# A change to a kernel

A Trainium2 kernel in Tile. Each change is traced through the code before it is run; then its result is given, and at the end why.

## The inputs

From the reference program:

~~~python
D_MODEL = 2048
BATCH = 1
SEQ = 256
DEPTH = 2
N_A_LAYERS = (DEPTH + 1) // 2
N_B_LAYERS = DEPTH - N_A_LAYERS
RET_HEADS = 8
RET_DK = D_MODEL // RET_HEADS
RET_DV = 2 * RET_DK
RET_VDIM = RET_HEADS * RET_DV
RET_CHUNK = 128
ROPE_BASE = 10000.0
GN_EPS = 1e-5
ATT_HEADS = 16
ATT_DH = D_MODEL // ATT_HEADS
MOBA_BLOCK = 256
MOBA_TOPK = 3
MOBA_QCHUNK = 16
REL_BUCKETS = 32
REL_MAX_DIST = 1024
D_FF = 4 * D_MODEL
PLE_DIM = 256
RMS_EPS = 1e-6
NEG_INF = -1e30
kernel_name = "yoco_retention_moba_hybrid"
_drawn_inputs = setup_inputs
def setup_inputs(seed: int = 0) -> dict:
    key = jax.random.key(seed)
    ks = jax.random.split(key, 20)
    f32 = jnp.float32
    def normal(k, shape, fan_in):
        return jax.random.normal(k, shape, f32) * (fan_in ** -0.5)
    def gain(k, shape):
        return 1.0 + 0.02 * jax.random.normal(k, shape, f32)
    ret_cols = 2 * D_MODEL + 2 * RET_VDIM
    return {
        "x": jax.random.normal(ks[0], (BATCH, SEQ, D_MODEL), f32),
        "p": jax.random.normal(ks[1], (DEPTH, BATCH, SEQ, PLE_DIM), f32),
        "ret_norm_g": gain(ks[2], (N_A_LAYERS, D_MODEL)),
        "ret_w_in": normal(ks[3], (N_A_LAYERS, D_MODEL, ret_cols), D_MODEL),
        "ret_w_out": normal(ks[4], (N_A_LAYERS, RET_VDIM, D_MODEL), RET_VDIM),
        "kv_norm_g": gain(ks[5], (D_MODEL,)),
        "w_kv": normal(ks[6], (D_MODEL, 2 * D_MODEL), D_MODEL),
        "att_norm_g": gain(ks[7], (N_B_LAYERS, D_MODEL)),
        "att_w_q": normal(ks[8], (N_B_LAYERS, D_MODEL, D_MODEL), D_MODEL),
        "att_w_o": normal(ks[9], (N_B_LAYERS, D_MODEL, D_MODEL), D_MODEL),
        "rel_bias": 0.5 * jax.random.normal(ks[10], (REL_BUCKETS, ATT_HEADS), f32),
        "mlp_norm_g": gain(ks[11], (DEPTH, D_MODEL)),
        "mlp_w_up": normal(ks[12], (DEPTH, D_MODEL, D_FF), D_MODEL),
        "mlp_w_down": normal(ks[13], (DEPTH, D_FF, D_MODEL), D_FF),
        "ple_norm_g": gain(ks[14], (DEPTH, D_MODEL)),
        "ple_w_up": normal(ks[15], (DEPTH, PLE_DIM, D_MODEL), PLE_DIM),
        "ple_w_gate": normal(ks[16], (DEPTH, D_MODEL, D_MODEL), D_MODEL),
        "final_norm_g": gain(ks[17], (D_MODEL,)),
    }
def setup_inputs(seed=0):
    import zlib
    import numpy as np
    out = dict(_drawn_inputs(seed))
    spreads = {}
    factors = {'kv_norm_g': 8.0,
     'att_norm_g': 8.0,
     'mlp_norm_g': 2.77,
     'ple_norm_g': 42.32,
     'final_norm_g': 8.08}
    for name, (base, spread) in spreads.items():
        noise = np.random.default_rng([zlib.crc32(name.encode()), seed]).standard_normal(out[name].shape)
        drawn = base * np.exp(spread * noise) if base else spread * noise
        out[name] = __import__('jax').numpy.asarray(drawn.astype(out[name].dtype))
    for name, factor in factors.items():
        out[name] = (out[name] * factor).astype(out[name].dtype)
    return out
~~~

## The kernel

This version passes the check below. Parts that the changes do not touch are left out, as marked.

~~~python
import math
from itertools import zip_longest
import numpy as np
import concourse.bacc as bacc
import concourse.bass as bass
import concourse.tile as tile
from concourse import mybir
from concourse.bass_utils import run_bass_kernel_spmd
F32 = mybir.dt.float32
F32R = mybir.dt.float32r
I32 = mybir.dt.int32
AF = mybir.ActivationFunctionType
ALU = mybir.AluOpType
AX = mybir.AxisListType
P = 128
S = 256
D = 2048
KD = D // P
DEPTH = 2
RH, RDK, RDV = 8, 256, 512
RV = RH * RDV
AH, DH = 16, 128
GH = 4
FF = 4 * D
FH = FF // 2
PD = 256
RMS_EPS = 1e-6
GN_EPS = 1e-5
NEG = -1e30
UC = 1024
LEAD = 4
LOOK = 4
SOON = 3
HOLD = 4
WARM = 9
FILL = 5
BR = 32
UPLEAD = 6
FAST = (3, 5, 7, 9, 11, 13)
MLP_ORDER = range(16)
RET_FAST = range(10, 16)
RET_ORDER = (0, 1, 2, 10, 3, 11, 4, 12, 5, 13, 6, 14, 7, 15, 8, 9)
RAWS = 3
RING = 3
G_RET, G_MLP0, G_PLE0, G_KV, G_ATT, G_MLP1, G_PLE1, G_FIN = range(8)
def order_a(tiles, per, lead):
    out = [(n, u) for u in range(per) for n in range(lead)]
    return out + [(n, u) for n in range(lead, tiles) for u in range(per)]
def pack(units):
    u = units.reshape(-1, 2, P, UC).transpose(0, 2, 1, 3)
    return u
def cut_a(w, lead):
    k, n = w.shape
    per, tiles = k // UC, n // P
    u = w.reshape(per, 8, P, tiles, P).transpose(3, 0, 2, 1, 4)
    u = u.reshape(tiles, per, P, UC)
    return np.stack([u[a, b] for a, b in order_a(tiles, per, lead)])
def cut_b(w):
    k, n = w.shape
    u = w.reshape(k // 256, 2, P, n // 512, 512).transpose(3, 0, 2, 1, 4)
    return u.reshape(-1, P, UC)
def cut_s(w):
    u = w.reshape(-1, 2, P, 2, 512).transpose(0, 1, 3, 2, 4).reshape(-1, 4, P, 512)[:, [0, 3, 2, 1]]
    return u.reshape(-1, 2, 2, P, 512).transpose(0, 1, 3, 2, 4).reshape(-1, P, UC)
def cut_d(w):
    u = w.reshape(4, 4, P, 2, 2, P).transpose(0, 3, 2, 4, 1, 5)
    return u.reshape(-1, P, UC)
class Core:
    def __init__(self, nc, tc, pools, io):
        self.nc, self.tc, self.io = nc, tc, io
        self.cp, self.wp, self.sp, self.pp = pools
        self.units, self.slots, self.tasks = [], [], {}
        self.pairs, self.prep, self.loaded, self.spent = [], [], 0, 0
    def begin(self, src, pair):
        s = {"first": len(self.units), "pair": len(self.pairs)}
        self.pairs.append({"src": src, "pair": pair})
        self.slots.append(s)
        return s
    def unit(self, src, j, mm):
        i = len(self.units)
        if j % 2 == 0:
            self.begin(src, j // 2)
        s = self.slots[-1]
        if i > 1:
            self.prep.append((i - (SOON if i < 12 + SOON else LOOK), lambda: self.narrow(s, j % 2)))
        self.units.append(lambda: mm(s["h"][:, j % 2], s["l"][:, j % 2]))
        return i
    def at(self, i, fn):
        self.tasks.setdefault(i, []).append(fn)
    def load(self, p):
        t = p["raw"] = self.wp.tile([P, 2, UC], F32, name="raw", tag="raw", bufs=RAWS)
        self.nc.sync.dma_start(t, self.io[p["src"]][p["pair"]])
    def loads(self):
        while self.loaded < min(len(self.pairs), self.spent + RAWS):
            self.load(self.pairs[self.loaded])
            self.loaded += 1
    def operand(self, s):
        for n in "hl":
            s[n] = self.wp.tile([P, 2, UC], F32R, name=f"w{n}", tag=f"w{n}", bufs=RING)
    def narrow(self, s, u):
        raw = self.pairs[s["pair"]]["raw"]
        if u == 0:
            self.operand(s)
        self.split(s["h"][:, u], s["l"][:, u], raw[:, u])
        self.spent += u
    def wide(self, s, src, n):
        self.operand(s)
        h, l = (s[x].rearrange("p a b -> p (a b)")[:, :n] for x in "hl")
        self.split(h, l, src.rearrange("p a b -> p (a b)")[:, :n])
    def run(self):
        for fn in self.tasks.pop(-1, []):
            fn()
        self.prep.reverse()
        for i, mm in enumerate(self.units):
            self.loads()
            while self.prep and self.prep[-1][0] <= i:
                self.prep.pop()[1]()
                self.loads()
            mm()
            for fn in self.tasks.pop(i, []):
                fn()
        while self.tasks:
            for fn in self.tasks.pop(min(self.tasks)):
                fn()
    def steps(self, i, gen, each=1):
        if not next(gen, True):
            self.at(i + 1, lambda: self.more(i + 1, gen, each))
    def more(self, i, gen, each):
        for _ in range(each):
            if next(gen, True):
                return
        self.at(i + 1, lambda: self.more(i + 1, gen, each))
    def bank(self, name, tag="mm", bufs=4):
        return self.pp.tile([P, 512], F32, name=name, tag=tag, bufs=bufs)
    def aux(self, name):
        return self.bank(name, "aux", 2)
    def slot(self, name, shape=(P, 512), dt=F32):
        return self.sp.tile(list(shape), dt, name=name, tag="s")
    def small(self, name):
        return self.slot(name, (P, S))
    def mm_a(self, ps, wh, wl, rhs, first, last, turned=False):
        mm = self.nc.tensor.matmul
        cut = [slice(k * P, (k + 1) * P) for k in range(8)]
        for low in (True, False) if turned else (False, True):
            for k, c in enumerate(cut):
                end = last and k == 7 and low != turned
                if low:
                    mm(ps[:, S:], wl[:, c], rhs[k][:, :S], start=False, stop=end)
                else:
                    mm(ps, wh[:, c], rhs[k], start=first and k == 0, stop=end)
    def phase_a(self, name, src, base, tiles, per, lead, rhs, evac):
        banks = {}
        for j, (n, u) in enumerate(order_a(tiles, per, lead)):
            def mm(wh, wl, n=n, u=u):
                if u == 0:
                    banks[n] = self.bank(f"{name}{n}", *(("y", 2) if 4 <= n < lead else ()))
                self.mm_a(banks[n], wh, wl, [rhs(u * 8 + k) for k in range(8)], u == 0, u == per - 1, u % 2 == 1)
            i = self.unit(src, base + j, mm)
            if u == per - 1:
                self.at(i, lambda n=n, i=i: self.steps(i, evac(n, banks.pop(n))))
    def phase_d(self, name, src, rhs, evac):
        banks = {}
        for u in range(4):
            for v in range(2):
                def mm(wh, wl, u=u, v=v):
                    m = self.nc.tensor.matmul
                    for n in (2 * v, 2 * v + 1):
                        if u == 0:
                            banks[n] = self.bank(f"{name}{n}")
                        ps = banks[n]
                        for j in range(4):
                            c, x = slice((4 * (n % 2) + j) * P, (4 * (n % 2) + j + 1) * P), rhs(4 * u + j)
                            m(ps, wh[:, c], x, start=u + j == 0, stop=False)
                            m(ps[:, S:], wl[:, c], x[:, :S], start=False, stop=u == 3 and j == 3)
                            if u + v + n == 0 and j == 1:
                                self.idle(FILL)
                i = self.unit(src, 2 * u + v, mm)
                if u == 3:
                    for n in (2 * v, 2 * v + 1):
                        self.at(i, lambda n=n, i=i: self.steps(i, evac(n, banks.pop(n))))
    def mm_b(self, ps, wh, wl, x, t, j, first, last):
        mm = self.nc.tensor.matmul
        c, a, b = slice(j * 512, (j + 1) * 512), slice(t * P, (t + 1) * P), slice(S + t * P, S + (t + 1) * P)
        mm(ps, x[:, a], wh[:, c], start=first, stop=False)
        mm(ps, x[:, a], wl[:, c], start=False, stop=False)
        mm(ps, x[:, b], wh[:, c], start=False, stop=last)
    def phase_b(self, name, src, base, per, rhs, evac):
        banks = []
        for u in range(per):
            def mm(wh, wl, u=u):
                if u == 0:
                    banks.extend(self.bank(f"{name}{t}_") for t in range(2))
                for j in range(2):
                    for t in range(2):
                        self.mm_b(banks[t], wh, wl, rhs(2 * u + j), t, j, u + j == 0, u == per - 1 and j == 1)
            i = self.unit(src, base + u, mm)
        self.at(i, lambda: evac(banks))
        return i
    def project(self, name, src, base, per, rhs, evac):
        for c in range(KD // 4):
            b = len(self.units)
            self.phase_b(f"{name}{c}_", src, base + c * per, per, rhs, lambda banks, c=c, i=b + per - 1: evac(c, banks, i))
    def split(self, dst_h, dst_l, src):
        self.nc.scalar.copy(dst_h, src)
        self.nc.vector.tensor_sub(dst_l, src, dst_h.bitcast(F32))
    def fold(self, dst, ps):
        self.nc.scalar.copy(dst, ps[:, :S])
        self.nc.vector.tensor_add(dst, dst, ps[:, S:])
    def scaled(self, n, g, src):
        t = self.slot(f"x{g}_{n}", dt=F32R)
        gs = self.g[:, g, n:n + 1]
        self.nc.scalar.activation(t[:, :S], src, AF.Copy, scale=gs)
        self.nc.vector.scalar_tensor_tensor(t[:, S:], src, gs, t[:, :S].bitcast(F32), op0=ALU.mult, op1=ALU.subtract)
        return t
    def scaled2(self, n, g, src):
        out = []
        for b in range(2):
            t = self.slot(f"x{g}_{n + b}", dt=F32R)
            out.append((t, src[:, b * S:(b + 1) * S], self.g[:, g, n + b:n + b + 1]))
        for t, x, gs in out:
            self.nc.scalar.activation(t[:, :S], x, AF.Copy, scale=gs)
        for t, x, gs in out:
            self.nc.vector.scalar_tensor_tensor(t[:, S:], x, gs, t[:, :S].bitcast(F32), op0=ALU.mult, op1=ALU.subtract)
        return [t for t, _, _ in out]
    def square(self, c):
        if c == 0:
            self.ssq = self.cp.tile([P, 2, KD // 4], F32, name="ssq", tag="ssq", bufs=2)
        for t in range(2):
            self.nc.scalar.activation(self.slot("sq"), self.h[c][:, t], AF.Square, accum_out=self.ssq[:, t, c:c + 1])
    def turn(self, c, a):
        ps = self.aux("xt")
        for b in range(2):
            for t in range(2):
                o, f = 2 * b + t, 2 * a + b
                self.nc.tensor.transpose(ps[:, o * P:(o + 1) * P], self.h[c][:, t, f * P:(f + 1) * P], self.ident)
        return ps
    def drip(self, c, when, gain):
        self.square(c)
        for a, i in enumerate(when):
            def first(a=a, i=i):
                ps = self.turn(c, a)
                def second():
                    n = 4 * c + 2 * a
                    self.xx[n], self.xx[n + 1] = self.scaled2(n, gain, ps)
                self.at(i + 1, second)
            self.at(i, first)
    def finish(self, c, i, gains):
        self.square(c)
        st = {}
        def turn():
            for a in range(2):
                st[a] = self.turn(c, a)
        def split(f, g, xs):
            n, b = 4 * c + f, f % 2
            xs[n] = self.scaled(n, g, st[f // 2][:, b * S:(b + 1) * S])
# ... lines 256 to 260 left out
    def rsqrt(self, dst, src, eps, n, scale=1.0):
        v = self.nc.vector
        a = self.cp.tile([P, n], F32, name="rs_a", tag="rs_a", bufs=2)
        y = self.cp.tile([P, n], F32, name="rs_y", tag="rs_y", bufs=2)
        w = self.cp.tile([P, n], F32, name="rs_w", tag="rs_w", bufs=2)
        v.tensor_scalar(a, src, scale, eps, op0=ALU.mult, op1=ALU.add)
        v.tensor_single_scalar(y.bitcast(I32), a.bitcast(I32), 1, ALU.logical_shift_right)
        v.tensor_scalar(y.bitcast(I32), y.bitcast(I32), -1, 0x5F3759DF, op0=ALU.mult, op1=ALU.add)
        for c in (3.0, 12.0, 768.0):
            v.tensor_mul(w, y, y)
            v.tensor_mul(w, w, a)
            v.scalar_tensor_tensor(y, w, c, y, op0=ALU.subtract, op1=ALU.mult)
        if dst is None:
            return y
        v.tensor_scalar_mul(dst, y, -1.0 / 8192.0)
    def stats_a(self):
        m = self.cp.tile([P, 2], F32, name="ms", tag="ms", bufs=2)
        self.nc.vector.reduce_sum(m, self.ssq, axis=AX.X)
        self.nc.vector.tensor_scalar_mul(m, m, 1.0 / D)
        self.rn = self.cp.tile([P, 2], F32, name="rn", tag="rn", bufs=2)
        self.rsqrt(self.rn, m, RMS_EPS, 2)
    def spread(self, r):
        ps = self.aux("rb")
        for t in range(2):
            self.nc.tensor.matmul(ps[:, t * P:(t + 1) * P], r[:, t:t + 1].to_broadcast([P, P]), self.ident, start=True, stop=True)
        rb = self.cp.tile([P, S], F32, name="rb", tag="rb", bufs=1)
        self.nc.scalar.copy(rb, ps[:, :S])
        return rb
    def stats_b(self):
        self.rb = self.spread(self.rn)
    def start(self):
        nc, cp, io = self.nc, self.cp, self.io
        self.g = cp.tile([P, 8, KD], F32, name="g")
        nc.scalar.dma_start(self.g, io["gains"])
        warm = cp.tile([P, 2], F32, name="warm")
        nc.vector.memset(warm, 0.0)
        nc.scalar.activation(warm, warm, AF.Silu)
        self.warm(WARM)
        self.h = [cp.tile([P, 2, 512], F32, name=f"h{c}") for c in range(KD // 4)]
        self.xt = [self.slot("xt", (P, 2, S)) for _ in range(KD // 2)]
        raw = self.wp.tile([P, 2, UC], F32, name="raw0", tag="raw", bufs=RAWS)
        first = io["ret_in"][0]
        dma = nc.sync.dma_start
        def load_x(q):
            dma(self.xt[q], io["xt"][:, 2 * q:2 * q + 2])
# ... lines 306 to 313 left out
        raw2 = self.pairs[1]["raw"] = self.wp.tile([P, 2, UC], F32, name="raw2", tag="raw", bufs=RAWS)
# ... lines 315 to 322 left out
        self.ident = cp.tile([P, P], F32, name="ident")
# ... lines 324 to 326 left out
        self.xx = {}
# ... lines 328 to 343 left out
    def warm(self, n):
        self.zero = self.slot("zero", dt=F32R)
        self.nc.vector.memset(self.zero.bitcast(F32), 0.0)
        self.idle(n)
    def idle(self, n):
        ps = self.bank("warm", "y", 2)
        for _ in range(n):
            self.nc.tensor.matmul(ps, self.zero[:, :P], self.zero, start=True, stop=True)
    def start_x(self, n):
        self.xx[n] = self.scaled(n, G_RET, self.xt[n // 2][:, n % 2])
    def load_h(self, c):
        self.nc.sync.dma_start(self.h[c], self.io["xn"][:, :, c * 512:(c + 1) * 512])
    def rot_tables(self):
        r = self.rb[:, None, :].to_broadcast([P, 2, S])
        self.nc.vector.tensor_mul(self.cs, self.cs, r)
    def rotate(self, raw, name):
        v = self.nc.vector
        t1, t2 = self.slot(name + "c", (P, 2, S)), self.slot(name + "s", (P, 2, S))
# ... lines 362 to 373 left out
    def retention(self):
        nc = self.nc
        mm = nc.tensor.matmul
        x, ot = {}, {}
        first = len(self.units)
# ... lines 379 to 386 left out
        for hd in range(RH):
            b, st = len(self.units), {}
            def dec(st=st, hd=hd):
                st["dec"] = self.slot("dec", (P, 384))
                nc.sync.dma_start(st["dec"], self.io["decay"][hd])
            self.at(b, dec)
            def evac_qk(n, ps, st=st, hd=hd):
                nm = "qk"[n // 2]
                if n % 2 == 0:
                    st[nm + "r"] = self.slot(nm + "r", (P, 2, S))
                self.fold(st[nm + "r"][:, n % 2], ps)
                yield
                if n % 2:
                    for _ in range(0 if hd else 8):
                        yield
                    st[nm] = self.rotate(st.pop(nm + "r"), nm)
# ... lines 403 to 425 left out
            def evac_v(banks, st=st):
                st["v"] = self.natural(banks, self.rn)
            self.phase_b(f"v{hd}_", "ret_in", hd * 24 + 8, KD // 2, lambda k: self.xx[k], evac_v)
            def values(st=st):
# ... lines 430 to 439 left out
                mv = self.cp.tile([P, 2, 2], F32, name="mv", tag="mv", bufs=2)
                for t in range(2):
                    bs = self.cp.tile([P, 6], F32, name="bs", tag="bs", bufs=2)
                    nc.vector.bn_stats(bs, ys[t])
                    nc.vector.bn_aggr(mv[:, t], bs)
                r = self.cp.tile([P, 2], F32, name="gr", tag="gr", bufs=2)
# ... lines 446 to 452 left out
            def evac_g(banks, st=st):
                for t in range(2):
                    gs = self.slot("gs")
                    nc.scalar.activation(gs, banks[t], AF.Silu, scale=self.rn[:, t:t + 1])
                    nc.vector.tensor_mul(gs, gs, st["y"][t])
                    st["y"][t] = gs
            self.phase_b(f"g{hd}_", "ret_in", hd * 24 + 16, KD // 2, lambda k: self.xx[k], evac_g)
            def turn(q, c, st=st):
                ps = self.aux("tr")
                for a in range(2):
                    for t in range(2):
                        nc.tensor.transpose(ps[:, (2 * a + t) * P:(2 * a + t + 1) * P], st["y"][t][:, (c + a) * P:(c + a + 1) * P], self.ident)
                yield
                if q in RET_FAST:
                    z = self.slot("z")
                    nc.scalar.copy(z, ps)
                    ps = z
                    yield
                parts = [self.block(x, ot, 2 * q, ps[:, :S], q in RET_FAST), self.block(x, ot, 2 * q + 1, ps[:, S:], False)]
                if q in RET_FAST:
                    parts.append(self.combine(x, q, ps))
                yield from self.both(parts)
            for c in range(2):
                self.at(b + 25 + c, lambda c=c, q=2 * hd + c, i=b + 25 + c, turn=turn: self.steps(i, turn(q, 2 * c)))
        for g in range(2):
            self.sweep(f"ret_out{g}_", "ret_out", g * RV // 256, RET_ORDER, RET_FAST, x, g, ((1, 2), (3, 4)) if g else ((3, 4), (5, 6)), G_MLP0)
    def add(self, gains):
        def evac(c, banks, i):
            for t in range(2):
                self.nc.vector.tensor_add(self.h[c][:, t], self.h[c][:, t], banks[t])
            self.finish(c, i, gains)
        return evac
    def natural(self, banks, r):
        hi, lo = [], []
        for t in range(2):
            a, b = self.slot("vh", dt=F32R), self.slot("vl", dt=F32R)
            sc = r[:, t:t + 1]
            self.nc.scalar.activation(a, banks[t], AF.Copy, scale=sc)
            self.nc.vector.scalar_tensor_tensor(b, banks[t], sc, a.bitcast(F32), op0=ALU.mult, op1=ALU.subtract)
            hi.append(a)
            lo.append(b)
        return hi, lo
    def both(self, gens):
        for _ in zip_longest(*gens):
            yield
    def block(self, x, st, k, src, half):
        if half:
            if st.get("c") is None:
                st["c"] = self.slot("ac", (P, 4, P), F32R)
                h, l = st["c"][:, 0], st["c"][:, 1]
            else:
                h, l = st["c"][:, 2], st["c"][:, 3]
                st["c"] = None
            src = src[:, :P]
            x[k, 0] = h, l
        else:
            z = self.slot("a", dt=F32R)
            h, l = z[:, :S], z[:, S:]
            for t in range(2):
                x[k, t] = z[:, t * P:(t + 1) * P], z[:, S + t * P:S + (t + 1) * P]
        self.nc.scalar.copy(h, src)
        yield
        self.nc.vector.tensor_sub(l, src, h.bitcast(F32))
        yield
    def combine(self, x, q, src):
        v = self.nc.vector
        z = src.rearrange("p (b c) -> p b c", b=4)
        f = self.slot("sf", (P, 4, P))
        v.tensor_sub(f[:, 0:2], z[:, 0::3], z[:, 1:2].to_broadcast([P, 2, P]))
        v.tensor_add(f[:, 2], f[:, 1], z[:, 0])
        v.tensor_sub(f[:, 3], z[:, 2], f[:, 2])
        yield
        h, l = self.slot("sh", dt=F32R), self.slot("sl", dt=F32R)
        f = f.rearrange("p a b -> p (a b)")
        self.nc.scalar.copy(h, f)
        yield
        self.nc.vector.tensor_sub(l, f, h.bitcast(F32))
        for n, name in enumerate(("S3", "S1", "S2", "S4")):
            x[q, name] = h[:, n * P:(n + 1) * P], l[:, n * P:(n + 1) * P]
        yield
    def sweep(self, name, src, first, order, fast, x, g, when, gain, rows=None):
        banks, left = {}, {}
        tags = {"P1": "y", "P5": "y", "Q6": "aux", "Q7": "aux"}
        def add(s, ops):
            for bank, _, _ in ops:
                left[bank] = left.get(bank, 0) + 1
            def mm():
                h, l = (s[n].rearrange("p a (b c) -> p (a b) c", b=2) for n in "hl")
                m = self.nc.tensor.matmul
                for bank, which, j in ops:
                    start = bank not in banks
                    if start:
                        banks[bank] = self.bank(f"{name}{bank}_", *((tags[bank], 2) if bank in tags else ()))
                    left[bank] -= 1
                    ps, (xh, xl) = banks[bank], x[which]
                    m(ps, xh, h[:, j], start=start, stop=False)
                    m(ps, xh, l[:, j], start=False, stop=False)
                    m(ps, xl, h[:, j], start=False, stop=left[bank] == 0)
            self.units.append(mm)
            return len(self.units) - 1
        for n, q in enumerate(order):
            a, b, due = 2 * q, 2 * q + 1, self.slots[-1 if n else -2]["first"]
            s = self.begin(src, first + q)
            if q in fast:
                add(s, [("C01", (q, "S4"), 1), ("C00", (b, 0), 2), ("P1", (a, 0), 0)])
                t = {"first": len(self.units), "pair": s["pair"]}
                self.slots.append(t)
                e = add(t, [("P5", (q, "S1"), 0), ("Q6", (q, "S2"), 1), ("C10", (b, 1), 2), ("Q7", (q, "S3"), 3)])
                self.prep.append((due, lambda s=s, t=t: self.sums(s, t)))
                self.prep.append((due, lambda s=s: self.corner(s)))
                self.prep.append((s["first"], lambda t=t: self.wide(t, t["t"], 2 * UC)))
            else:
                for r in range(2):
                    i = add(s, [(f"C{r}{c}", (k, r), j) for c, ks in ((0, ((a, 0), (b, 2))), (1, ((a, 3), (b, 1)))) for k, j in ks])
                self.prep.append((due, lambda s=s: self.whole(s)))
        last = when is not None and g == 1
        self.at(i - 1, lambda: self.collect(banks, g, 0, rows))
        self.at(i, lambda: self.collect(banks, g, 1, rows))
        for fn, u in zip(self.shared(banks, g, rows), (e + 1, e + 2) + ((i, i) if last else (i + 1, i + 2))):
            self.at(u, fn)
        if when is not None:
            def end():
                for c in range(2):
                    self.drip(2 * g + c, [i + k for k in when[c]], gain)
            self.at(i if last else i + 2, end)
    def accumulate(self, h, src, t, rows, sign=1):
        v = self.nc.vector
        if rows:
            c = t if sign > 0 else 2 + t
            v.scalar_tensor_tensor(h, src, rows["r2"][:, c:c + 1], h, op0=ALU.mult, op1=ALU.add)
        else:
            (v.tensor_add if sign > 0 else v.tensor_sub)(h, h, src)
    def collect(self, banks, g, t, rows):
        for c in range(2):
            self.accumulate(self.h[2 * g + c][:, t], banks[f"C{t}{c}"], t, rows)
    def shared(self, banks, g, rows):
        v = self.nc.vector
        z = {}
        def into(t, c, src, sign=1):
            self.accumulate(self.h[2 * g + c][:, t], src, t, rows, sign)
        def one():
            z["q"], z["u"] = self.slot("q"), self.slot("u")
            self.nc.scalar.copy(z["q"], banks["P1"])
            into(0, 0, z["q"])
        def two():
            v.tensor_sub(z["q"], z["q"], banks["Q6"])
            v.tensor_add(z["u"], z["q"], banks["P5"])
            into(0, 1, z["u"], -1)
        def three():
            v.tensor_add(z["q"], z["q"], banks["Q7"])
            into(1, 0, z["q"])
        def four():
            v.tensor_add(z["q"], z["q"], banks["P5"])
            into(1, 1, z["q"], -1)
        return [one, two, three, four]
    def whole(self, s):
        self.wide(s, self.pairs[s["pair"]]["raw"], 2 * UC)
        self.spent += 1
    def corner(self, s):
        self.wide(s, self.pairs[s["pair"]]["raw"], 3 * UC // 2)
        self.spent += 1
    def sums(self, s, t):
        v = self.nc.vector
        t["t"] = self.wp.tile([P, 2, UC], F32, name="tsum", tag="tsum")
        r, o = (z.rearrange("p a (b c) -> p (a b) c", b=2) for z in (self.pairs[s["pair"]]["raw"], t["t"]))
        v.tensor_add(o[:, 0::3], r[:, 0:2], r[:, 3:4].to_broadcast([P, 2, 512]))
        v.tensor_add(o[:, 1], o[:, 0], r[:, 1])
        v.tensor_add(o[:, 2], o[:, 1], r[:, 2])
    def mlp(self, layer, gains):
        nc = self.nc
        v = nc.vector
        st = {}
        b = len(self.units)
        def rows():
            st["r2"] = self.cp.tile([P, 4], F32, name="r2", tag="r2", bufs=2)
            v.tensor_mul(st["r2"][:, :2], self.rn, self.rn)
            v.tensor_scalar_mul(st["r2"][:, 2:], st["r2"][:, :2], -1.0)
        self.at(b + 4, self.stats_a)
        self.at(b + 6, rows)
        x, pair = {}, {}
        for half in range(2):
            def evac_up(n, ps, half=half):
                q = n // 2
                if n % 2 == 0:
                    pair[q] = self.slot("t", (P, 2, S))
                t = pair[q][:, n % 2]
                self.fold(t, ps)
                yield
                v.scalar_tensor_tensor(t, t, 0.0, t, op0=ALU.max, op1=ALU.mult)
                parts = []
                if n % 2:
                    z = pair.pop(q)
                    if q in FAST:
                        parts.append(self.combine(x, q, z.rearrange("p a b -> p (a b)")))
                        next(parts[0])
                yield
                yield from self.both([self.block(x, st, n, t, q in FAST and n % 2 == 0)] + parts)
            self.phase_a(f"up{half}_", f"mlp_up{layer}", half * 64, 32, 2, 1 if half else UPLEAD, lambda k: self.xx[k], evac_up)
            for g in range(2):
                when = (((2, 3), (5, 7)) if g else ((3, 4), (5, 6))) if half else None
                self.sweep(f"dn{half}{g}_", f"mlp_dn{layer}", (half * 2 + g) * FH // 256, MLP_ORDER, FAST, x, g, when, gains[0], st)
    def ple(self, layer, gains):
        nc = self.nc
        b = len(self.units)
        st = {"up": {}}
        def hold():
            self.xx = {}
        self.at(b + 2, lambda: st.update(x=self.xx))
        self.at(b + 11, hold)
        def load_p():
            st["p"] = self.slot("p", (P, 2, S))
            nc.sync.dma_start(st["p"], self.io["pt"][layer])
        def split_p():
            st["ph"], st["pl"] = self.slot("ph", (P, 2, S), F32R), self.slot("pl", (P, 2, S), F32R)
            self.split(st["ph"], st["pl"], st.pop("p"))
        self.at(b - 10, load_p)
        self.at(b - 6, split_p)
        for c in range(4):
            def mm(wh, wl, c=c):
                for t in range(2):
                    ps = self.bank(f"pu{c}_{t}")
                    for j in range(2):
                        x = st["ph"][:, j, t * P:(t + 1) * P], st["pl"][:, j, t * P:(t + 1) * P]
                        w = wh[:, j * 512:(j + 1) * 512], wl[:, j * 512:(j + 1) * 512]
                        for n, (a, b) in enumerate(((0, 0), (0, 1), (1, 0))):
                            nc.tensor.matmul(ps, x[a], w[b], start=j + n == 0, stop=j == 1 and n == 2)
                    st["up"][c, t] = self.slot(f"pu{c}_{t}")
                    nc.scalar.copy(st["up"][c, t], ps)
            self.unit(f"ple_up{layer}", c, mm)
        self.at(b + 4, self.stats_a)
        def evac(c, banks, i):
            rn = self.rn
            def gate(t):
                s = self.slot("gt")
                nc.scalar.activation(s, banks[t], AF.Sigmoid, scale=rn[:, t:t + 1])
                nc.vector.tensor_mul(s, s, st["up"][c, t])
                nc.vector.tensor_add(self.h[c][:, t], self.h[c][:, t], s)
            def rest():
                gate(1)
                self.finish(c, i + 1, gains)
            gate(0)
            self.at(i + 1, rest)
        if gains != [G_FIN]:
            self.project(f"gt{layer}_", f"ple_gate{layer}", 0, KD // 2, lambda k: st["x"][k], evac)
            return
        self.last(st, f"ple_gate{layer}")
    def last(self, st, src):
        nc = self.nc
        per, hold = KD // 2, HOLD
        b = len(self.units)
        fin = {"ssq": {}}
        def gains():
            for c in range(4):
                fin["g", c] = self.slot(f"gf{c}")
                row = self.io["gfin"]
                nc.sync.dma_start(fin["g", c], bass.AP(tensor=row.tensor, offset=row.offset + c * 512, ap=[[0, P], [1, 512]]))
        self.at(b, gains)
        def flip():
            for c in range(4):
                nc.vector.tensor_scalar_mul(fin["g", c], fin["g", c], -1.0 / 8192.0)
        self.at(b + 4, flip)
        def gate(c, t, bank, cuts=1):
# ... lines 715 to 717 left out
            if c == 0:
                fin["ssq"][t] = self.cp.tile([P, 4 + t], F32, name=f"fssq{t}")
# ... lines 720 to 724 left out
                nc.vector.tensor_mul(s[:, p], s[:, p], st["up"][c, t][:, p])
                nc.vector.tensor_add(h[:, p], h[:, p], s[:, p])
                nc.scalar.activation(self.slot("sq")[:, p], h[:, p], AF.Square, accum_out=fin["ssq"][t][:, c + i:c + i + 1])
            if cuts == 1:
                nc.vector.tensor_mul(h, h, fin["g", c])
        def evac(c, banks, i):
            if c == 0:
                fin["rn"] = self.rn
            for t in range(2):
                gate(c, t, banks[t])
        for c in range(3):
            self.phase_b(f"gl{c}_", src, c * per, per, lambda k: st["x"][k], lambda banks, c=c: evac(c, banks, 0))
        banks, held = [], []
        def mm(wh, wl, u):
            if u == 0:
                banks.extend(self.bank(f"gl3_{t}_") for t in range(2))
            held.append((u, wh, wl))
            if per - hold <= u < per - 1:
                return
            for t in range(2):
                for v, h, l in held:
                    for j in range(2):
                        self.mm_b(banks[t], h, l, st["x"][2 * v + j], t, j, v + j == 0, v == per - 1 and j == 1)
                if u == per - 1:
                    if t:
                        gate(3, 1, banks[1], 2)
                        for c in (0, 2, 3):
                            scale(0, c)
                        norm(1)
                        for c in (0, 1, 3, 2):
                            scale(1, c)
                    else:
                        gate(3, 0, banks[0])
                        norm(0)
            held.clear()
        def norm(t):
            m = self.cp.tile([P, 1], F32, name=f"fm{t}")
            nc.vector.reduce_sum(m, fin["ssq"][t], axis=AX.X)
            fin["r", t] = self.rsqrt(None, m, RMS_EPS, 1, 1.0 / D)
        def scale(t, c):
            r = fin["r", t]
            h = self.h[c][:, t]
            if (t, c) == (1, 3):
                nc.vector.scalar_tensor_tensor(h, h, r, fin["g", c], op0=ALU.mult, op1=ALU.mult)
            elif c == 0:
                nc.vector.tensor_scalar_mul(h, h, r)
            else:
                nc.scalar.activation(h, h, AF.Copy, scale=r)
            q = nc.scalar if (t, c) == (1, 2) else nc.sync
            q.dma_start(self.io["out"][t * P:(t + 1) * P, c * 512:(c + 1) * 512], h)
        for u in range(per):
            self.unit(src, 3 * per + u, lambda wh, wl, u=u: mm(wh, wl, u))
    def bias_rows(self, i):
        nc, cp, io = self.nc, self.cp, self.io
        st = {}
        def load():
            st["rb"] = cp.tile([33, AH], F32, name="relb")
            nc.vector.memset(st["rb"][32:33], NEG)
            nc.sync.dma_start(st["rb"][:32], io["rel_bias"])
            st["oh"] = self.slot("oh", (33, 384))
            nc.sync.dma_start(st["oh"], io["onehot"])
        def rows():
            ps = self.aux("bv")
            nc.tensor.matmul(ps[:AH, :384], st["rb"], st["oh"], start=True, stop=True)
            st["bv"] = self.slot("bv", (AH, 384))
            nc.vector.tensor_copy(st["bv"], ps[:AH, :384])
        def store():
            nc.scalar.dma_start(io["bvec"], st["bv"][:, None, :].to_broadcast([AH, BR, 384]))
# ... lines 793 to 795 left out
    def attention(self):
        nc = self.nc
        mm = nc.tensor.matmul
        first = len(self.units)
# ... lines 800 to 802 left out
        def q_scale():
            sc["s"] = self.cp.tile([P, 2], F32, name="qs")
            nc.vector.tensor_scalar_mul(sc["s"], self.rn, DH ** -0.5)
        self.at(first + 8, q_scale)
        self.ot = {}
        for g in range(AH // GH):
            b, st = len(self.units), {}
            def table(st=st, g=g):
                st["T"] = []
                bv = self.io["bvec"]
                for j in range(0, GH, 2):
                    t = self.slot("T", (P, 2, S))
                    for q in range(0, P, BR):
                        src = bass.AP(tensor=bv.tensor, offset=bv.offset + (g * GH + j) * BR * 384 + 127 - q, ap=[[383, BR], [BR * 384, 2], [1, S]])
                        nc.sync.dma_start(t[q:q + BR], src)
                    st["T"] += [t[:, 0], t[:, 1]]
            self.at(b, table)
            def evac_k(n, ps, st=st):
                t = self.small("kt")
                self.fold(t, ps)
                yield
                yield
                nc.vector.tensor_mul(t, t, self.rb)
                x = self.slot("kx", dt=F32R)
                self.split(x[:, :S], x[:, S:], t)
                st["k", n] = x
            def evac_q(n, ps, st=st):
                t = self.small("qt")
                self.fold(t, ps)
                yield
                x = self.slot("qx", dt=F32R)
                self.split(x[:, :S], x[:, S:], t)
                st["q", n] = x
            self.phase_a(f"ak{g}_", "att", g * 24, GH, 2, LEAD if g == 0 else 1, lambda k: self.xx[k], evac_k)
            self.phase_a(f"aq{g}_", "att", g * 24 + 8, GH, 2, 1, lambda k: self.x2[k], evac_q)
            def logits(j, st=st):
# ... lines 839 to 848 left out
                mx = self.cp.tile([P, 2], F32, name="mx", tag="mx", bufs=2)
                sm = self.cp.tile([P, 2], F32, name="sm", tag="sm", bufs=2)
# ... lines 851 to 861 left out
            def turn(j, st=st):
                p = st.pop(("p", j))
                ps = self.aux("pt")
                for i, (c, o) in enumerate(((0, 0), (1, 1), (2, 2))):
                    nc.tensor.transpose(ps[:, o * P:(o + 1) * P], p[:, c * P:(c + 1) * P], self.ident)
                st["t", j] = []
                for c in (slice(0, S), slice(S, 384)):
                    n = c.stop - c.start
                    x = self.slot("px", (P, 2 * n), F32R)
                    self.split(x[:, :n], x[:, n:], ps[:, c])
                    st["t", j].append(x)
            def evac_v(banks, st=st):
                st["v"] = self.natural(banks, self.rn)
# ... lines 875 to 894 left out
def program(nc, io):
    with tile.TileContext(nc) as tc, tc.manual_schedule(), \
            tc.tile_pool(name="const", bufs=1) as cp, tc.tile_pool(name="w", bufs=1) as wp, \
            tc.tile_pool(name="slots", bufs=61) as sp, \
            tc.tile_pool(name="psum", bufs=1, space=bass.MemoryType.PSUM) as pp, \
            tc.tile_pool(name="dram", bufs=1, space=bass.MemoryType.DRAM) as dp:
        io["bvec"] = dp.tile([AH, BR, 384], F32, name="bvec")
        c = Core(nc, tc, (cp, wp, sp, pp), io)
        c.at(-1, c.start)
        c.retention()
        c.x2 = {}
        c.bias_rows(len(c.units) + 10)
        c.mlp(0, [G_PLE0])
        c.ple(0, [G_KV, G_ATT])
        c.attention()
        c.mlp(1, [G_PLE1])
        c.ple(1, [G_FIN])
        c.run()
def shape_constants():
    f = np.float32
    half = RDK // 2
# ... lines 916 to 929 left out
def kernel(x, p, ret_norm_g, ret_w_in, ret_w_out, kv_norm_g, w_kv, att_norm_g, att_w_q, att_w_o,
# ... lines 931 to 933 left out
    gains = np.stack([arr(g) for g in (ret_norm_g[0], mlp_norm_g[0], ple_norm_g[0], kv_norm_g, att_norm_g[0],
                                       mlp_norm_g[1], ple_norm_g[1], final_norm_g)])
    w_in, w_kv, w_q = arr(ret_w_in)[0], arr(w_kv), arr(att_w_q)[0]
    parts = []
    for h in range(RH):
        q, k = h * RDK, D + h * RDK
        v, g = 2 * D + h * RDV, 2 * D + RV + h * RDV
        qk = np.concatenate([w_in[:, q:q + RDK], w_in[:, k:k + RDK]], 1)
        parts += [cut_a(qk, 1) if h else cut_d(qk), cut_b(w_in[:, v:v + RDV]), cut_b(w_in[:, g:g + RDV])]
    data = {"ret_in": pack(np.concatenate(parts))}
    parts = []
    for g in range(AH // GH):
        c = slice(g * GH * DH, (g + 1) * GH * DH)
        parts += [cut_a(w_kv[:, :D][:, c], LEAD if g == 0 else 1), cut_a(w_q[:, c], 1), cut_b(w_kv[:, D:][:, c])]
    data["att"] = pack(np.concatenate(parts))
    out = arr(ret_w_out)[0]
    data["ret_out"] = pack(np.concatenate([cut_s(out[:, :1024]), cut_s(out[:, 1024:])]))
    data["att_o"] = pack(cut_b(arr(att_w_o)[0]))
    for i in range(DEPTH):
        up, dn = arr(mlp_w_up)[i], arr(mlp_w_down)[i]
        data[f"mlp_up{i}"] = pack(np.concatenate([cut_a(up[:, :FH], UPLEAD), cut_a(up[:, FH:], 1)]))
        parts = [cut_s(dn[:FH, :1024]), cut_s(dn[:FH, 1024:]), cut_s(dn[FH:, :1024]), cut_s(dn[FH:, 1024:])]
        data[f"mlp_dn{i}"] = pack(np.concatenate(parts))
        data[f"ple_up{i}"] = pack(cut_b(arr(ple_w_up)[i]))
        data[f"ple_gate{i}"] = pack(cut_b(arr(ple_w_gate)[i]))
    data["xt"] = x[0].T.reshape(KD, P, S).transpose(1, 0, 2)
    data["xn"] = x[0].reshape(2, P, D).transpose(1, 0, 2)
    data["gfin"] = arr(final_norm_g)[None]
    data["pt"] = p[:, 0].transpose(0, 2, 1).reshape(DEPTH, 2, P, S).transpose(0, 2, 1, 3)
    data["gains"] = gains.reshape(8, KD, P).transpose(2, 0, 1)
    data["rel_bias"] = rel_bias
    data.update(shape_constants())
    data = {k: np.ascontiguousarray(a) for k, a in data.items()}
    nc = bacc.Bacc("TRN2", target_bir_lowering=False, num_devices=1, dynamic_dma_scratch_size=1024)
    io = {k: nc.dram_tensor(k, a.shape, F32, kind="ExternalInput").ap() for k, a in data.items()}
    io["out"] = nc.dram_tensor("out", (S, D), F32, kind="ExternalOutput").ap()
# ... lines 970 to 973 left out
~~~

## The check

Each version is built for the chip and then run in the instruction-level simulator with its race detector on. The run must end, and the outputs must be finite and agree with the reference within bounds. A version can fail by a data race, a semaphore race, a deadlock, NaN or inf, wrong values, a read of memory that it has not written, or a refusal by the build. The simulator fills memory that was never written with NaN and refuses most reads of bytes that still belong to an earlier tile. Tile gives a tile its slot at its first write; tiles of one tag take their slots in the order in which the code first writes them, while other ready work may be reordered; a deadlock over slots is found when the kernel is built. The race detector takes semaphore waits and drains, with what follows from them, as order. Queue order serves between TensorE's matmuls and transposes, except in the row-tile case below; on another engine it does not order a compute instruction's write after an earlier compute instruction's read, whatever the distance. It also counts as data races, when nothing orders them, two engines on one PSUM bank and 32-partition quadrant, reads included; two matmuls from different row tiles of one tiling mode into one bank and quadrant; and two Pool instructions in which different Q7 cores both read or both write the same 16 partitions, the cores being counted from each operand's start partition. A wait on an engine's compute instruction covers its earlier compute instructions. Most reads of SBUF or PSUM bytes last written under another tensor's name are refused, padding included.

## Change 1, to the kernel above

~~~diff
--- before.py
+++ after.py
@@ -22,7 +22,6 @@
 AH, DH = 16, 128
 GH = 4
 FF = 4 * D
-FH = FF // 2
 PD = 256
 RMS_EPS = 1e-6
 GN_EPS = 1e-5
@@ -36,8 +35,9 @@
 FILL = 5
 BR = 32
 UPLEAD = 6
-FAST = (3, 5, 7, 9, 11, 13)
-MLP_ORDER = range(16)
+PART = 16
+MIX = (0, 1, 2, 3, 4)
+LAST = (1, 3, 5)
 RET_FAST = range(10, 16)
 RET_ORDER = (0, 1, 2, 10, 3, 11, 4, 12, 5, 13, 6, 14, 7, 15, 8, 9)
 RAWS = 3
@@ -76,13 +76,14 @@
         self.pairs.append({"src": src, "pair": pair})
         self.slots.append(s)
         return s
-    def unit(self, src, j, mm):
+    def unit(self, src, j, mm, ahead=None):
         i = len(self.units)
         if j % 2 == 0:
             self.begin(src, j // 2)
         s = self.slots[-1]
         if i > 1:
-            self.prep.append((i - (SOON if i < 12 + SOON else LOOK), lambda: self.narrow(s, j % 2)))
+            due = self.slots[-1 - ahead]["first"] if ahead else i - (SOON if i < 12 + SOON else LOOK)
+            self.prep.append((due, lambda: self.narrow(s, j % 2)))
         self.units.append(lambda: mm(s["h"][:, j % 2], s["l"][:, j % 2]))
         return i
     def at(self, i, fn):
@@ -103,10 +104,17 @@
             self.operand(s)
         self.split(s["h"][:, u], s["l"][:, u], raw[:, u])
         self.spent += u
+    def high(self, s, src, n):
+        self.operand(s)
+        self.nc.scalar.copy(s["h"].rearrange("p a b -> p (a b)")[:, :n], src.rearrange("p a b -> p (a b)")[:, :n])
+    def low(self, s, src, n):
+        h, l, w = (x.rearrange("p a b -> p (a b)")[:, :n] for x in (s["h"], s["l"], src))
+        self.nc.vector.tensor_sub(l, w, h.bitcast(F32))
     def wide(self, s, src, n):
-        self.operand(s)
-        h, l = (s[x].rearrange("p a b -> p (a b)")[:, :n] for x in "hl")
-        self.split(h, l, src.rearrange("p a b -> p (a b)")[:, :n])
+        self.high(s, src, n)
+        self.low(s, src, n)
+    def raw(self, s):
+        return self.pairs[s["pair"]]["raw"]
     def run(self):
         for fn in self.tasks.pop(-1, []):
             fn()
@@ -148,14 +156,14 @@
                     mm(ps[:, S:], wl[:, c], rhs[k][:, :S], start=False, stop=end)
                 else:
                     mm(ps, wh[:, c], rhs[k], start=first and k == 0, stop=end)
-    def phase_a(self, name, src, base, tiles, per, lead, rhs, evac):
+    def phase_a(self, name, src, base, tiles, per, lead, rhs, evac, ahead=None):
         banks = {}
         for j, (n, u) in enumerate(order_a(tiles, per, lead)):
             def mm(wh, wl, n=n, u=u):
                 if u == 0:
                     banks[n] = self.bank(f"{name}{n}", *(("y", 2) if 4 <= n < lead else ()))
                 self.mm_a(banks[n], wh, wl, [rhs(u * 8 + k) for k in range(8)], u == 0, u == per - 1, u % 2 == 1)
-            i = self.unit(src, base + j, mm)
+            i = self.unit(src, base + j, mm, ahead)
             if u == per - 1:
                 self.at(i, lambda n=n, i=i: self.steps(i, evac(n, banks.pop(n))))
     def phase_d(self, name, src, rhs, evac):
@@ -283,7 +291,7 @@
         ps = self.aux("rb")
         for t in range(2):
             self.nc.tensor.matmul(ps[:, t * P:(t + 1) * P], r[:, t:t + 1].to_broadcast([P, P]), self.ident, start=True, stop=True)
-        rb = self.cp.tile([P, S], F32, name="rb", tag="rb", bufs=1)
+        rb = self.slot("rb", (P, S))
         self.nc.scalar.copy(rb, ps[:, :S])
         return rb
     def stats_b(self):
@@ -475,7 +483,8 @@
             for c in range(2):
                 self.at(b + 25 + c, lambda c=c, q=2 * hd + c, i=b + 25 + c, turn=turn: self.steps(i, turn(q, 2 * c)))
         for g in range(2):
-            self.sweep(f"ret_out{g}_", "ret_out", g * RV // 256, RET_ORDER, RET_FAST, x, g, ((1, 2), (3, 4)) if g else ((3, 4), (5, 6)), G_MLP0)
+            for _ in self.sweep(f"ret_out{g}_", "ret_out", g * RV // 256, 0, RET_ORDER, RET_FAST, x, g, ((1, 2), (3, 4)) if g else ((3, 4), (5, 6)), G_MLP0):
+                pass
     def add(self, gains):
         def evac(c, banks, i):
             for t in range(2):
@@ -530,9 +539,11 @@
         for n, name in enumerate(("S3", "S1", "S2", "S4")):
             x[q, name] = h[:, n * P:(n + 1) * P], l[:, n * P:(n + 1) * P]
         yield
-    def sweep(self, name, src, first, order, fast, x, g, when, gain, rows=None):
+    def sweep(self, name, src, first, base, order, fast, x, g, when, gain, rows=None, mixed=False):
         banks, left = {}, {}
         tags = {"P1": "y", "P5": "y", "Q6": "aux", "Q7": "aux"}
+        if mixed:
+            tags["C11"] = "y"
         def add(s, ops):
             for bank, _, _ in ops:
                 left[bank] = left.get(bank, 0) + 1
@@ -551,24 +562,34 @@
             self.units.append(mm)
             return len(self.units) - 1
         for n, q in enumerate(order):
-            a, b, due = 2 * q, 2 * q + 1, self.slots[-1 if n else -2]["first"]
-            s = self.begin(src, first + q)
+            a, b = 2 * q, 2 * q + 1
+            s = self.begin(src, first + q - base)
+            back = [z["first"] for z in self.slots[-3:-1]]
+            due = back[0] if mixed or n == 0 else back[1]
             if q in fast:
                 add(s, [("C01", (q, "S4"), 1), ("C00", (b, 0), 2), ("P1", (a, 0), 0)])
                 t = {"first": len(self.units), "pair": s["pair"]}
                 self.slots.append(t)
                 e = add(t, [("P5", (q, "S1"), 0), ("Q6", (q, "S2"), 1), ("C10", (b, 1), 2), ("Q7", (q, "S3"), 3)])
-                self.prep.append((due, lambda s=s, t=t: self.sums(s, t)))
-                self.prep.append((due, lambda s=s: self.corner(s)))
-                self.prep.append((s["first"], lambda t=t: self.wide(t, t["t"], 2 * UC)))
+                if mixed:
+                    self.prep.append((due, lambda s=s: self.high(s, self.raw(s), 3 * UC // 2)))
+                    self.prep.append((due, lambda s=s, t=t: self.sums(s, t)))
+                    self.prep.append((back[1], lambda s=s: self.corner(s, False)))
+                    self.prep.append((back[1], lambda t=t: self.wide(t, t["t"], 2 * UC)))
+                else:
+                    self.prep.append((due, lambda s=s, t=t: self.sums(s, t)))
+                    self.prep.append((due, lambda s=s: self.corner(s)))
+                    self.prep.append((s["first"], lambda t=t: self.wide(t, t["t"], 2 * UC)))
             else:
                 for r in range(2):
                     i = add(s, [(f"C{r}{c}", (k, r), j) for c, ks in ((0, ((a, 0), (b, 2))), (1, ((a, 3), (b, 1)))) for k, j in ks])
                 self.prep.append((due, lambda s=s: self.whole(s)))
+            yield
         last = when is not None and g == 1
-        self.at(i - 1, lambda: self.collect(banks, g, 0, rows))
+        self.at(i if mixed else i - 1, lambda: self.collect(banks, g, 0, rows))
         self.at(i, lambda: self.collect(banks, g, 1, rows))
-        for fn, u in zip(self.shared(banks, g, rows), (e + 1, e + 2) + ((i, i) if last else (i + 1, i + 2))):
+        late = (e + 3, e + 4) if mixed else (i, i) if last else (i + 1, i + 2)
+        for fn, u in zip(self.shared(banks, g, rows), (e + 1, e + 2) + late):
             self.at(u, fn)
         if when is not None:
             def end():
@@ -608,8 +629,10 @@
     def whole(self, s):
         self.wide(s, self.pairs[s["pair"]]["raw"], 2 * UC)
         self.spent += 1
-    def corner(self, s):
-        self.wide(s, self.pairs[s["pair"]]["raw"], 3 * UC // 2)
+    def corner(self, s, both=True):
+        if both:
+            self.high(s, self.raw(s), 3 * UC // 2)
+        self.low(s, self.raw(s), 3 * UC // 2)
         self.spent += 1
     def sums(self, s, t):
         v = self.nc.vector
@@ -630,27 +653,39 @@
         self.at(b + 4, self.stats_a)
         self.at(b + 6, rows)
         x, pair = {}, {}
-        for half in range(2):
-            def evac_up(n, ps, half=half):
-                q = n // 2
-                if n % 2 == 0:
-                    pair[q] = self.slot("t", (P, 2, S))
-                t = pair[q][:, n % 2]
-                self.fold(t, ps)
-                yield
-                v.scalar_tensor_tensor(t, t, 0.0, t, op0=ALU.max, op1=ALU.mult)
-                parts = []
-                if n % 2:
-                    z = pair.pop(q)
-                    if q in FAST:
-                        parts.append(self.combine(x, q, z.rearrange("p a b -> p (a b)")))
-                        next(parts[0])
-                yield
-                yield from self.both([self.block(x, st, n, t, q in FAST and n % 2 == 0)] + parts)
-            self.phase_a(f"up{half}_", f"mlp_up{layer}", half * 64, 32, 2, 1 if half else UPLEAD, lambda k: self.xx[k], evac_up)
+        tiles, blocks = FF // P, FF // 256
+        fast = [q for q in range(blocks) if q % (PART // 2) in (MIX if q < blocks - PART // 2 else LAST)]
+        def evac_up(n, ps):
+            q = n // 2
+            if n % 2 == 0:
+                pair[q] = self.slot("t", (P, 2, S))
+            t = pair[q][:, n % 2]
+            self.fold(t, ps)
+            yield
+            nc.scalar.activation(t, t, AF.Relu)
+            nc.scalar.activation(t, t, AF.Square)
+            gens = [self.block(x, st, n, t, q in fast and n % 2 == 0)]
+            if n % 2:
+                z = pair.pop(q)
+                if q in fast:
+                    gens.append(self.combine(x, q, z.rearrange("p a b -> p (a b)")))
+            yield from self.both(gens)
+        up, dn = f"mlp_up{layer}", f"mlp_dn{layer}"
+        def x_up(k):
+            return self.xx[k]
+        self.phase_a("up0_", up, 0, PART, 2, UPLEAD, x_up, evac_up)
+        for part in range(tiles // PART):
+            last = part == tiles // PART - 1
+            b = part * PART // 2
             for g in range(2):
-                when = (((2, 3), (5, 7)) if g else ((3, 4), (5, 6))) if half else None
-                self.sweep(f"dn{half}{g}_", f"mlp_dn{layer}", (half * 2 + g) * FH // 256, MLP_ORDER, FAST, x, g, when, gains[0], st)
+                when = (((2, 3), (5, 7)) if g else ((3, 4), (5, 6))) if last else None
+                sw = self.sweep(f"dn{part}{g}_", dn, (part * 2 + g) * PART // 2, b, range(b, b + PART // 2), fast, x, g, when, gains[0], st, not last)
+                for p in range(PART // 2):
+                    if not last:
+                        n = (part + 1) * PART + g * PART // 2 + p
+                        self.phase_a(f"up{n}_", up, 2 * n, 1, 2, 1, x_up, lambda _, ps, n=n: evac_up(n, ps), 2)
+                    next(sw)
+                next(sw, None)
     def ple(self, layer, gains):
         nc = self.nc
         b = len(self.units)
@@ -951,8 +986,8 @@
     data["att_o"] = pack(cut_b(arr(att_w_o)[0]))
     for i in range(DEPTH):
         up, dn = arr(mlp_w_up)[i], arr(mlp_w_down)[i]
-        data[f"mlp_up{i}"] = pack(np.concatenate([cut_a(up[:, :FH], UPLEAD), cut_a(up[:, FH:], 1)]))
-        parts = [cut_s(dn[:FH, :1024]), cut_s(dn[:FH, 1024:]), cut_s(dn[FH:, :1024]), cut_s(dn[FH:, 1024:])]
+        data[f"mlp_up{i}"] = pack(np.concatenate([cut_a(up[:, :PART * P], UPLEAD), cut_a(up[:, PART * P:], 1)]))
+        parts = [cut_s(dn[k:k + PART * P, c:c + 1024]) for k in range(0, FF, PART * P) for c in (0, 1024)]
         data[f"mlp_dn{i}"] = pack(np.concatenate(parts))
         data[f"ple_up{i}"] = pack(cut_b(arr(ple_w_up)[i]))
         data[f"ple_gate{i}"] = pack(cut_b(arr(ple_w_gate)[i]))
~~~

### Trace

1. The hunks in order.
- Constants: `PART = 16`, `MIX`, `LAST = (1, 3, 5)` replace `FAST`, `MLP_ORDER`, `FH`.
- `unit` and `phase_a`: `ahead` picks the prep time of a narrow, touching rings `wh`/`wl` (3) and `raw` (3).
- `high`, `low`, `wide`, `raw`: the split in two halves.
- `spread`: `rb` moves from const to tag `s` (61 slots).
- `retention`: the generator is drained.
- `sweep`: becomes a generator with `base` and `mixed`; `C11` goes to tag `y` when mixed; new due times, and `collect`/`shared` times.
- `corner`: optional high half.
- `mlp`: four parts; up tiles of the next part interleave with sweeps; ReLU and square go to ScalarE.
- Host: `cut_a`/`cut_s` repacked by part.

2. Host layout against indices. Up: 16 tiles give units 0..31. Tile n≥16 starts at unit 32+2(n-16)=2n, which is `2 * n` with pair n. Down: a 2048-row by 1024-column piece gives 8 pairs, and `(part * 2 + g) * PART // 2` starts at 0, 8, 16... with `first + q - base`. For part 1, q=8, g=0: 16+0. The weights match the operands.

3. Do mixed preps come before their matmuls and fit ring 3? Slot order is U0, s0, t0, U1, s1, t1. U1 is due at `slots[-3]` = s0, s1 high and sums at t0, s1 low and t1 wide at U1. At s0 the live set is s0, t0, U1; at t0 it is t0, U1, s1; at U1 it is U1, s1, t1. Three each time. Middle non-fast trip: U6 is due at U5 (U5, s5, U6), s6 at s5. First trip: the first U is due at relative unit 28, when A14, A15 and U are live. Into the last part, n=0 is due at U7. Dues never decrease. `spent` rises after the last raw read, and `tsum` is read by `wide` before the next `sums`. The ring closes.

4. Can three `y` users share two slots when mixed? With MIX 0..4, P1 and P5 start at n=0, and C11 first appears at n=5. With e the last fast unit, `one` reads P1 at e+1; units e+1, e+2 are the up tile, and C11 is first written at e+4. P5 is read last at task e+4, C11 at i. The next P1 is at i+3. `mm` holds C00, C01, C10 and one up bank, folded at its last unit by the first step of `evac_up`. Four banks suffice.

5. Are activations right and ready? Relu then Square gives max(t,0) squared, both legal on ScalarE. `block` and `combine` keep their sources. `MIX` has five halves per part, so one `ac` tile spans two parts; 5+5+5+3=18 halves is even. The names (a,0), (b,0), (b,1), S1..S4 asked by `sweep` are those written. Values hold.

6. Slots of tag `s` in mixed parts: a fast block holds 3.5, another 2, so a part holds 23.5. At g=1, p=0: 16 `xx` + 23.5 + 14 for four next blocks = 53.5, plus a few of `t`, `sf`, `a`; below 61. `rb` in attention adds one lifetime; the deciding lines of attention are partly left out, so its margin stays open.

7. Last part, not mixed: blocks 24..31, fast 25, 27, 29, that is n=1, 3, 5. Does the `aux` tag (2 slots) still serve both drips and Q6/Q7? Let i be the last unit of g=0. `when` is `((3, 4), (5, 6))`, and `self.at(i if last else i + 2, end)` runs `end` at i+2. The drips then call `turn` (an `aux` tile `xt`) in tasks i+3, i+4, i+5, i+6, each read by `scaled2` one task later. The g=1 sweep runs at the same time: n=0 is units i+1, i+2; n=1 is fast, with s at i+3 and t at i+4. Among the ops of t are `("Q6", ...)` and `("Q7", ...)`, both `aux`. Formerly the first fast block was 3, whose t unit was i+8, after the last drip at i+6 and its `scaled2` at i+7. Retention also has three plain blocks first.

8. The code order of first writes in `aux` is now: xt1 (task i+3), Q6 and Q7 (unit i+4), xt2 (task i+4), xt3, xt4. Q7 needs xt1's slot; `scaled2` of xt1 is issued after unit i+4. Suppose the scheduler can bring that forward. Then xt2 needs Q6 or Q7 released. In g=1 of the last part Q6 is last read by `two` at e+2, where e is the t unit of n=5; Q7 is last read by `three` at i of that sweep. So both stay held through further matmuls.

9. Could reordering save it, with the later Q6 matmuls passing xt2's transposes on TensorE? Reading Q6 in `two` uses `z["q"]`, whose first write is in `one`: `self.nc.scalar.copy(z["q"], banks["P1"])`. That is a tile of tag `s`, and tiles of that tag are first written in code order. Before it in code order stand the `x` tiles of `scaled2` for xt2, xt3 and xt4, each reading its `xt` bank. The cycle is: xt2 waits for Q6's release; the release waits for `two`; `two` waits for the first write of `q`; that waits behind the first write of the tile scaled from xt2; that waits for xt2. Q7's release needs `q` as well. No legal order breaks it, and it lies in mlp(0) already.

10. Other places: the `drip` of g=1 starts at `i` of its own sweep, where `three` and `four` have been issued first, so its aux use has no such overlap. `C11` in the last part is in `mm`, with four banks C00, C01, C10, C11 after the mixed ones were collected. The Q banks of g=0 are read by i+1, before i+4. These close.

11. Ranking: the `aux` cycle is certain on every schedule and is found when the kernel is built, ahead of any value check. The possible slot pressure in attention is minor beside it. The forecast is a deadlock over the PSUM slots of `aux`, from `LAST` placing a fast block second in the final sweep.

Verdict before the run: it deadlocks (chance of passing: 5 in 100).

### Result

The version deadlocked.

~~~text
DeadlockException: Deadlock detected!
Tile xt_11253 (needed by I-11254, InstMatmult from kernel.py::243) is waiting for a slot of tag 'aux' of pool 'psum' (bufs=2); all of that tag's slots are held by dn31_Q6__11242, dn31_Q7__11249.
If the tiles on a line above must be live at the same time, raise bufs= for their tag or give some of them another tag.
  line 1005, in kernel: program(nc, io)
  line 931, in program: with tile.TileContext(nc) as tc, tc.manual_schedule(), \
~~~

## Trying a fix

Steps 7 to 9 found this fault. The waiting `xt_11253` is their xt2; `dn31_Q6__11242` and `dn31_Q7__11249` hold both `aux` slots (bufs=2). `LAST` starting at 1 sets it off. A repair must put the first fast block after the drips.

~~~diff
--- before.py
+++ after.py
@@ -38,5 +38,5 @@
 PART = 16
 MIX = (0, 1, 2, 3, 4)
-LAST = (1, 3, 5)
+LAST = (3, 4, 5)
 RET_FAST = range(10, 16)
 RET_ORDER = (0, 1, 2, 10, 3, 11, 4, 12, 5, 13, 6, 14, 7, 15, 8, 9)
~~~

The first Q6 and Q7 writes move from unit i+4 to i+8, after the last drip at i+6 and its reader at i+7. Three fast blocks stay, the last one still n=5, and the 18 halves stay even. Adjacent fast blocks need at most three ring tiles, and each `tsum` is read before the next sums. The shared `ac` tile lives two blocks longer. The main risk is a hidden shortage of `s` slots in attention, where `rb` now takes one. Chance of passing: 77 in 100.

The patched version passed the check.

The run confirms that three fast blocks, now at n=3 to 5, pass the check; the patched version was not run on a chip. The patch cures the fault. It gives up the alternating places in the last part. "A repair must put the first fast block after the drips" is too strong: moving the drips before it would also part the lifetimes.

## Why change 1 failed

Banks that stay open through a sweep must not take every slot of a tag between its short-lived `xt` tiles if the release of each such bank waits on readers that stand behind those of the later `xt` tiles. Here Q6 and Q7 took both slots of `aux`. The rule comes from tiles of one tag being first written in code order, in PSUM and in tag `s` alike. The old `FAST` began at 3, so three plain blocks covered the drips before any Q bank opened.

On a chip. The build stops while the instructions are being ordered, so no program exists and nothing reaches a chip.

The trace in hindsight. The forecast was right, by the cause that the message reports. Steps 7 to 9 decided it and hold. The blocks give 5+5+5+3 = 18 halves, and the patched version keeps that count.

Step 6 left the margin in attention open because of left-out lines. The patched version keeps `rb` in tag `s`, so the 61 slots suffice there; it also keeps `C11` in tag `y` of step 4 and the due rules of step 3. The name `dn31` carries no layer; that the message speaks of `mlp(0)` is likely, since both layers have this sweep and that one comes first in code order.

To carry over. When a change moves the first block that opens long-lived PSUM banks, lay its unit number beside the tasks of the previous phase that use the same tag. Check that each of those tiles is written and read before the banks open, or that the banks leave a slot of the tag free, or that one of them can be released without waiting for those tiles.
